# A change to a kernel

A Trainium2 kernel in Tile. Each change is traced through the code before it is run; then its result is given, and at the end why.

## The inputs

From the reference program:

~~~python
D_MODEL = 1024
BATCH = 1
SEQ = 256
DEPTH = 2
GRID_W = 64
CTX_LEN = 256
CHUNK = 64
GLA_HEADS = 4
GLA_DK = 64
GLA_DV = 128
GLA_GATE_RANK = 16
GLA_GATE_TAU = 16.0
ATT_Q_HEADS = 8
ATT_KV_HEADS = 2
ATT_HEAD_DIM = 64
ATT_GROUP = ATT_Q_HEADS // ATT_KV_HEADS
ROPE_AXIS_DIM = ATT_HEAD_DIM // 2
ROPE_THETA = 10000.0
Q_BLOCK = 128
HGRN_HEADS = 8
HGRN_DF = 128
HGRN_DV = D_MODEL // HGRN_HEADS
D_FF = ((8 * D_MODEL + 3 * 256 - 1) // (3 * 256)) * 256
EVEN_SIZES = (GLA_HEADS * GLA_DK, GLA_HEADS * GLA_DK, GLA_HEADS * GLA_DV, GLA_HEADS * GLA_DV, 2 * GLA_GATE_RANK,
              ATT_Q_HEADS * ATT_HEAD_DIM, ATT_KV_HEADS * ATT_HEAD_DIM, ATT_KV_HEADS * ATT_HEAD_DIM)
ODD_SIZES = (HGRN_HEADS * HGRN_DF,) * 3 + (HGRN_HEADS * HGRN_DV,) * 2
EVEN_MIX = GLA_HEADS * GLA_DV + ATT_Q_HEADS * ATT_HEAD_DIM
ODD_MIX = HGRN_HEADS * HGRN_DV
N_EVEN = (DEPTH + 1) // 2
N_ODD = DEPTH // 2
EPS = 1e-6
ADA_CHUNKS = 6
H_A = 8
Q_LORA = 256
KV_LORA = 128
NOPE_DIM = 64
def setup_inputs(seed=0):
    out = dict(first_inputs(seed))
    for name, value in second_inputs(seed + 1).items():
        if name != "x":
            out[name + "_2"] = value
    return out
def setup_inputs(seed=0):
    import zlib
    import numpy as np
    out = dict(_drawn_inputs(seed))
    spreads = {}
    factors = {'norm_post_mix': 3.748,
     'norm_pre_ffn': 3.39,
     'norm_post_ffn': 4.23,
     'gla_b_gate': 8.0,
     'gla_out_norm': 5.585,
     'att_q_norm': 8.0,
     'att_k_norm': 8.0,
     'hgrn_lower_bounds': 8.0,
     'hgrn_out_norm': 6.597,
     'norm1_g_2': 8.0,
     'norm2_g_2': 6.705,
     'mla_q_norm_g_2': 8.0,
     'mla_w_uq_2': 4.082,
     'mla_kv_norm_g_2': 8.0,
     'mla_qn_g_2': 8.0,
     'mla_kn_g_2': 8.0,
     's5_a_re_f_2': 64.0,
     's5_a_im_f_2': 59.496,
     's5_b_re_f_2': 64.0,
     's5_b_im_f_2': 64.0,
     's5_c_re_f_2': 64.0,
     's5_c_im_f_2': 64.0,
     's5_log_dt_f_2': 64.0,
     's5_a_re_b_2': 64.0,
     's5_a_im_b_2': 59.832,
     's5_b_re_b_2': 64.0,
     's5_b_im_b_2': 64.0,
     's5_c_re_b_2': 64.0,
     's5_c_im_b_2': 64.0,
     's5_log_dt_b_2': 64.0}
    for name, (base, spread) in spreads.items():
        noise = np.random.default_rng([zlib.crc32(name.encode()), seed]).standard_normal(out[name].shape)
        drawn = base * np.exp(spread * noise) if base else spread * noise
        out[name] = jnp.asarray(drawn.astype(out[name].dtype))
    for name, factor in factors.items():
        out[name] = (out[name] * factor).astype(out[name].dtype)
    return out
~~~

## The kernel

This version passes the check below. Parts that the changes do not touch are left out, as marked.

~~~python
from contextlib import ExitStack
import numpy as np
import concourse.bass as bass
import concourse.tile as tile
from concourse import mybir
F32 = mybir.dt.float32
F32R = mybir.dt.float32r
I32 = mybir.dt.int32
AF = mybir.ActivationFunctionType
ALU = mybir.AluOpType
AX = mybir.AxisListType
PSUM = bass.MemoryType.PSUM
P = 128
# ... lines 14 to 21 left out
PACK = (("cc1", (8, 2)), ("cc2", (8, 2)), ("ident", (128,)), ("selmod", (8,)), ("sel4", (1,)),
        ("hsel", (2,)), ("perm32", (128,)), ("perm16", (32,)), ("blk64", (128,)), ("gains1", (2, 4, 8)),
# ... lines 24 to 29 left out
def in_turn(streams):
    streams = list(streams)
    while streams:
        for g in list(streams):
            if next(g, True) is None:
                yield
            else:
                streams.remove(g)
class Squares:
    def __init__(self, K, N, kt, rows, tag):
        self.K, self.N, self.kt, self.rows, self.tag, self.k, self.ps = K, N, kt, rows, tag, 0, None
    def add(self, src):
# ... lines 42 to 45 left out
        sq = K.sm.tile([P, 512], F32, tag="sq", name=K.n("sq"), bufs=2)
        K.nc.scalar.activation(sq[:rows, :N], src, AF.Square)
        j = k % 4
        K.nc.tensor.matmul(self.ps[32 * j:32 * j + 32, :N], K.ones[:rows, :32], sq[:rows, :N], start=k < 4,
                           stop=k + 4 >= self.kt, skip_group_check=True)
    def rstd(self):
        K, nc, N = self.K, self.K.nc, self.N
        used = 32 * min(self.kt, 4)
        cp = K.sm.tile([P, 512], F32, tag="nt", name=K.n("cp"), bufs=3)
        nc.vector.tensor_copy(cp[:used, :N], self.ps[:used, :N])
        nt = N // P
        p2 = K.psum(self.tag)
        for t in range(nt):
            nc.tensor.matmul(p2[:, t:t + 1], cp[:used, t * P:(t + 1) * P], K.sel4[:used], start=True, stop=True)
        r = K.sm.tile([P, 4], F32, tag="rs", name=K.n("rs"))
        K.rstd_rows(p2[:, :nt], self.kt * self.rows, nt, r[:, :nt])
        bc = K.psum(self.tag)
        for t in range(nt):
            nc.tensor.matmul(bc[:, t * P:(t + 1) * P], r[:, t:t + 1].to_broadcast([P, P]), K.ident,
                             start=True, stop=True)
        return bc
class Kern:
    def __init__(self, tc, A, ctx, dbg=None):
# ... lines 69 to 72 left out
        self.wp = ep(name="wp", bufs=3)
        self.mp = ep(name="mp", bufs=2)
        self.dr = ep(name="dr", bufs=1, space=bass.MemoryType.DRAM)
        self.Xp = ep(name="Xp", bufs=2)
        self.sm = ep(name="sm", bufs=4)
        self.ps = ep(name="ps", bufs=1, space=PSUM)
# ... lines 79 to 89 left out
    def n(self, s):
        self.uid += 1
        return f"{s}_{self.uid}"
    BANKS = {"pm": 1, "pl": 3, "pa": 2, "pb": 2}
    def psum(self, tag):
        return self.ps.tile([P, 512], F32, tag=tag, name=self.n(tag), bufs=self.BANKS[tag])
# ... lines 96 to 112 left out
    def split(self, raw, nk, C, eng=0):
        nc = self.nc
        hi = self.wp.tile([P, nk, C], F32R, tag="hi", name=self.n("hi"), bufs=3)
# ... lines 116 to 120 left out
        mm = self.nc.tensor.matmul
# ... lines 122 to 127 left out
    def linear_fm(self, *a, **k):
        for _ in self.linear_steps(*a, **k):
            pass
    def linear_steps(self, Wd, X, N, consume, xoff=0, kx=0, first=0, tick=False, ends=False):
        nt, _, nk, M = Wd.shape
        ks = [(k, kx + k) for k in range(nk)]
        def weights(c):
            raw = self.wp.tile([P, nk, M], F32, tag="raw", name=self.n("raw"), bufs=4)
# ... lines 136 to 140 left out
        for c in range(tail):
# ... lines 142 to 151 left out
            yield
        if tail < nt:
            ws = [weights(c) for c in range(tail, nt)]
            pss = [self.psum("pl") for _ in ws]
# ... lines 156 to 159 left out
    def linear_tm(self, Wd, X, ntt, consume):
        mm = self.nc.tensor.matmul
        nch, parts, _, nk, C = Wd.shape
        last = parts * nk - 1
        for c in range(nch):
            pss = [self.psum(t) for t in ("pl", "pl", "pl", "pa")[:ntt]]
            for h in range(parts):
                raw = self.wp.tile([P, nk, C], F32, tag="raw", name=self.n("raw"), bufs=4)
# ... lines 168 to 189 left out
    def mods_group(self, s, W, l, g, out, b, pool, bufs):
        nc = self.nc
        ps = self.psum("pm")
        for k in range(KT):
            for h in range(2):
                raw = pool.tile([P, 1024], F32, tag="mraw", name=self.n("mraw"), bufs=bufs)
# ... lines 196 to 200 left out
        cp = self.sm.tile([P, 512], F32, tag="sq", name=self.n("modcp"), bufs=2)
        nc.scalar.copy(cp, ps)
        p2 = self.psum("pm")
        for q in range(4):
            nc.tensor.matmul(p2[:, q * 8:(q + 1) * 8], cp[:, q * P:(q + 1) * P], self.selmod, start=True, stop=True)
        nc.vector.tensor_tensor(
            out[:, :, 2 * g:2 * g + 2, :].rearrange("p v c (jl q) -> p v (c jl) q", q=4),
            p2[:, :32].rearrange("p (q v j) -> p v j q", q=4, v=2),
            b[:, 16 * g:16 * g + 16].rearrange("p (j q) -> p j q", q=4)[:, None, :, :].to_broadcast([P, 2, 4, 4]),
            ALU.add)
    def rstd_rows(self, ss_tok, n, width, out):
        v = self.nc.vector
        ms = self.sm.tile([P, width], F32, tag=f"ms{width}", name=self.n("ms"), bufs=3)
        v.tensor_scalar(ms, ss_tok, 1.0 / n, EPS, ALU.mult, ALU.add)
        y = self.sm.tile([P, width], F32, tag=f"ms{width}", name=self.n("ms"), bufs=3)
        v.tensor_scalar(y.bitcast(I32), ms.bitcast(I32), -0.5, float(0x5F3759DF), ALU.mult, ALU.add)
        t = self.sm.tile([P, width], F32, tag=f"ms{width}", name=self.n("ms"), bufs=3)
        for i in range(3):
            v.tensor_tensor(t, y, y, ALU.mult)
            v.scalar_tensor_tensor(t, t, -0.5, ms, ALU.mult, ALU.mult)
            v.scalar_tensor_tensor(out if i == 2 else y, t, 1.5, y, ALU.add, ALU.mult)
    def rms_bc(self, src, N, kt=KT, rows=P, tag="pa"):
# ... lines 223 to 226 left out
    def squares(self, segs):
        return [Squares(self, b - a, KT, P, tag) for (v, a, b), tag in zip(segs, ("pa", "pb"))]
    def vecA(self, scale, gain, tag):
        t = self.sm.tile([P, 2, KT], F32, tag="vecA", name=self.n("vecA"))
        self.nc.vector.scalar_tensor_tensor(t, scale, 1.0, gain[:, None, :].to_broadcast([P, 2, KT]),
                                            ALU.add, ALU.mult)
        return t
    def vecP(self, m, gain):
        t = self.sm.tile([P, 2, KT], F32, tag="vecA", name=self.n("vecP"))
        self.nc.vector.tensor_tensor(t, m, gain[:, None, :].to_broadcast([P, 2, KT]), ALU.mult)
# ... lines 237 to 241 left out
    def norm_tiles(self, N):
        return [self.Xp.tile([P, KT, N], F32R, tag="X", name=self.n("X")) for _ in range(2)]
# ... lines 244 to 252 left out
    def norm_parts(self, X, x, Av, shift, segs, accs):
        nc = self.nc
        hi, lo = X
        for (v, a, b), bc in zip(segs, [acc.rstd() for acc in accs]):
            n = b - a
            for k in range(KT):
                t = self.sm.tile([P, 512], F32, tag="nt", name=self.n("nt"), bufs=3)[:, :n]
# ... lines 260 to 267 left out
    def residual_rms(self, x, y, Pv, segs, accs):
        nc = self.nc
        new = self.squares(segs)
        for (v, a, b), bc, acc2 in zip(segs, [acc.rstd() for acc in accs], new):
            n = b - a
            for k in range(KT):
                t = self.sm.tile([P, 512], F32, tag="nt", name=self.n("nt"), bufs=3)[:, :n]
# ... lines 275 to 278 left out
    def gated_readout_rows(self, ps_o, h, gain, pool, ss):
        nc = self.nc
        sq = self.sm.tile([P, 512], F32, tag="sq", name=self.n("sq"), bufs=2)
        n = ps_o.shape[1]
        nc.scalar.activation(sq[:, :n], ps_o, AF.Square)
        for tt in range(n // P):
            nc.tensor.matmul(ss[:, 2 * tt + h:2 * tt + h + 1], sq[:, tt * P:(tt + 1) * P], self.ones[:, :1],
# ... lines 286 to 292 left out
    def even_mixer(self, X, mix):
        nc, A = self.nc, self.A
        mm = nc.tensor.matmul
# ... lines 296 to 300 left out
        zp = self.psum("pa")
        for tt in range(4):
            mm(zp[:32, tt * P:(tt + 1) * P], V[:, tt, 640:672], self.ident, start=True, stop=True)
# ... lines 304 to 309 left out
        for t in range(2):
            a = mix.tile([P, 2, 512], F32, tag="g4", name=self.n("gla_a"), bufs=8)
            ab = mix.tile([P, 2, 512], F32, tag="g4", name=self.n("gla_ab"), bufs=8)
            for d in range(2):
                lp = self.psum("pa")
# ... lines 315 to 323 left out
        K2 = [mix.tile([P, 2, 512], F32, tag="g4", name=self.n("K2"), bufs=8) for _ in range(2)]
        Q2 = [mix.tile([P, 2, 512], F32, tag="g4", name=self.n("Q2"), bufs=8) for _ in range(2)]
        qd = [mix.tile([P, 512], F32, tag="qd", name=self.n("qd"), bufs=2) for _ in range(2)]
# ... lines 327 to 329 left out
        ss = self.psum("pb")
        gains = self.even_gains
        def consume(i, ps, *_):
# ... lines 333 to 340 left out
            elif i < 9:
                sq = self.sm.tile([P, 512], F32, tag="sq", name=self.n("sq"), bufs=2)
                nc.scalar.activation(sq, ps, AF.Square)
                j = 8 if i == 4 else 2 * (i - 5)
                for tt in range(4):
                    mm(ss[:, 10 * tt + j:10 * tt + j + 2], sq[:, tt * P:(tt + 1) * P], self.hsel, start=True, stop=True)
# ... lines 347 to 352 left out
        tiles = self.linear_steps(A["ew_fm"], X, 512, consume)
        for _ in range(4):
            next(tiles)
        M = []
        gla = in_turn([self.gla(t, ga[t], K2[t], Q2[t], qd[t], V, sog, gains, M, mix) for t in range(2)])
        for _ in tiles:
            next(gla)
        M += [self.Xp.tile([P, KT, 512], F32R, tag="X", name=self.n("M")) for _ in range(2)]
        for _ in in_turn([gla, self.gqa(qa, kg, ss, V, M, mix)]):
# ... lines 362 to 368 left out
    def gla(self, t, a, K2, Q2, qd, V, sog, gains, M, mix):
        nc = self.nc
        mm = nc.tensor.matmul
# ... lines 372 to 376 left out
        for h in range(2):
            ps = self.psum("pa")
# ... lines 379 to 383 left out
        for lev in range(7):
# ... lines 385 to 392 left out
            for h in range(2):
                ps = self.psum("pa")
# ... lines 395 to 397 left out
                nc.vector.copy_predicated(S[:, h].rearrange("p (t i) -> p t i", t=4),
                                          self.masks[:, lev, None, :].to_broadcast([P, 4, P]),
# ... lines 400 to 402 left out
            t2 = mix.tile([P, 2, nb], F32, tag=f"tot{t}_{lev}", name=self.n("tot"))
# ... lines 404 to 406 left out
            yield
        S128 = g4("S128")
        for h in range(2):
            ps = self.psum("pa")
# ... lines 411 to 420 left out
        for h in range(2):
            ps = self.psum("pa")
# ... lines 423 to 429 left out
        yield
        ss = self.psum("pa")
        oS = []
        for h in range(2):
            po = self.psum("pa")
            vs = slice((2 * t + h) * P, (2 * t + h + 1) * P)
            for j in range(2):
                mm(po[:, 256:512], V[:, j, vs], S256[:, h, j * 256:(j + 1) * 256], start=j == 0, stop=False,
                   skip_group_check=True)
            for tt in (2, 3, 0, 1):
                o = po[:, tt * P:(tt + 1) * P]
# ... lines 441 to 443 left out
            self.dbg(f"gla_o{2 * t + h}", po)
            oS.append(self.gated_readout_rows(po, h, gains[:, 2:3], mix, ss))
        r = self.sm.tile([P, 8], F32, tag="rs16", name=self.n("rs"))
        self.rstd_rows(ss[:, :8], P, 8, r)
        for h in range(2):
            bc = self.psum("pa")
            for tt in range(4):
                mm(bc[:, tt * P:(tt + 1) * P], r[:, tt * 2 + h:tt * 2 + h + 1].to_broadcast([P, P]), self.ident,
# ... lines 452 to 460 left out
    def gqa(self, qa, kg, ss, V, M, mix):
        nc, A = self.nc, self.A
        mm = nc.tensor.matmul
        r = self.sm.tile([P, 4, 10], F32, tag="rs40", name=self.n("rs"), bufs=2)
        self.rstd_rows(ss[:, :40], 64, 40, r.rearrange("p t h -> p (t h)"))
        rq = self.sm.tile([P, 4, 10], F32, tag="rs40", name=self.n("rq"), bufs=2)
        nc.vector.tensor_scalar(rq, r, 0.125, None, ALU.mult)
        bc = self.psum("pb")
        for h in range(2):
            for tt in range(4):
                mm(bc[64 * h:64 * h + 64, tt * P:(tt + 1) * P], r[:, tt, 8 + h:9 + h].to_broadcast([P, 64]),
                   self.ident, start=True, stop=True, skip_group_check=True)
        nc.vector.tensor_tensor(kg, kg, bc, ALU.mult)
        kz = [mix.tile([P, 512], F32, tag=f"kz{h}", name=self.n("kz")) for h in range(2)]
        cs = mix.tile([P, 2, 256], F32, tag="rope", name=self.n("rope"))
        nc.sync.dma_start(cs, A["rope0"])
        def rope(x, outs):
            sw = self.psum("pb")
            mm(sw[:, :256], self.perm32, x, start=True, stop=True)
            t = self.sm.tile([P, 512], F32, tag="nt", name=self.n("nt"), bufs=3)
            nc.vector.tensor_tensor(t[:, :256], sw[:, :256], cs[:, 1], ALU.mult)
            nc.vector.tensor_tensor(x, x, cs[:, 0], ALU.mult)
            for o, rs in outs:
                nc.vector.tensor_tensor(o[rs], x[rs], t[rs, :256], ALU.add)
        for h in range(2):
            rs = slice(64 * h, 64 * h + 64)
            nc.gpsimd.memset(kz[h][64 - 64 * h:128 - 64 * h, :], 0.0)
            nc.gpsimd.tensor_copy(kz[h][rs, :256], kg[rs, :256])
        rope(kg[:, 256:512], [(kz[h][:, 256:512], slice(64 * h, 64 * h + 64)) for h in range(2)])
        for t in range(4):
            rope(qa[:, t, 256:512], [(qa[:, t, 256:512], slice(0, P))])
        yield
        def units():
            for t in range(4):
                yield from self.pair_units(
                    [(qa[:, t], kz[h], V, slice(512 + 64 * h, 576 + 64 * h),
                      lambda tt, t=t, h=h: rq[:, tt, 2 * t + h:2 * t + h + 1]) for h in range(2)],
                    lambda po, t=t: self.put_hl(po, M, 4 + t))
        yield from self.attend(units(), mix)
    def odd_mixer(self, X, mix):
# ... lines 501 to 523 left out
        def proj(p):
            al, ac, Kl, Kc, Q2 = g4("al"), g4("ac"), g4("Kl"), g4("Kc"), g4("Q2")
            q = mix.tile([P, 2, 256], F32, tag="q", name=self.n("q"), bufs=2)
            def consume(i, ps, *_):
                if i < 4:
                    h, d = i // 2, 1 - i % 2
                    hd = 2 * p + h
                    for neg in range(2):
                        s = self.sm.tile([P, 512], F32, tag="nt", name=self.n("sg"), bufs=3)
# ... lines 533 to 550 left out
        for p in range(2):
            for _ in self.hgrn_pair(p, *st.pop(p), V, sog, gain, mix):
                pass
            st[p + 2] = proj(p + 2)
        for _ in in_turn([self.hgrn_pair(p, *st.pop(p), V, sog, gain, mix) for p in (2, 3)]):
            pass
        self.dbg("hgrn_o", sog)
        M = [self.Xp.tile([P, KT, 256], F32R, tag="X", name=self.n("M")) for _ in range(2)]
# ... lines 559 to 562 left out
    def hgrn_pair(self, p, al, ac, Kl, Kc, Q2, q, V, sog, gain, mix):
        nc = self.nc
        mm = nc.tensor.matmul
# ... lines 566 to 571 left out
        ps = self.psum("pa")
# ... lines 573 to 581 left out
        for lev in range(8):
# ... lines 583 to 585 left out
            if lev < 7:
                KC = g2("KC").rearrange("p h n -> p (h n)")
                nc.scalar.copy(vw(KC, 0, [[2 * m, nb], [m, 2], [1, m]]), vw(Kl, 0, pat))
                ps = self.psum("pa")
# ... lines 590 to 592 left out
                nc.vector.copy_predicated(S.rearrange("p h (t i) -> p (h t) i", t=2),
                                          self.masks[:, lev, None, :].to_broadcast([P, 4, P]),
                                          ps.rearrange("p (t i) -> p t i", t=4))
                nc.vector.tensor_tensor(vw(Kl, 0, pat), vw(Kl, 0, pat), self.dyadic(m, DS, nb, tl, "k"), ALU.mult)
            else:
                S128 = g2("S128")
                ps = self.psum("pa")
# ... lines 600 to 616 left out
            yield
        ss = self.psum("pb")
        oS = []
        for h in range(2):
            ps = self.psum("pb")
# ... lines 622 to 628 left out
            po = self.psum("pa")
            vs = slice((2 * p + h) * P, (2 * p + h + 1) * P)
            for j in range(2):
                mm(po[:, :256], V[:, j, vs], S256[:, j * 256:(j + 1) * 256], start=j == 0, stop=False,
                   skip_group_check=True)
            for tt in range(2):
                ts = slice(tt * P, (tt + 1) * P)
                mm(po[:, ts], V[:, 2 + tt, vs], S[:, h, ts], start=False, stop=False, skip_group_check=True)
                mm(po[:, ts], V[:, 3 - tt, vs], S128[:, h, ts], start=False, stop=True, skip_group_check=True)
            oS.append(self.gated_readout_rows(po[:, :256], h, gain, mix, ss))
        r = self.sm.tile([P, 8], F32, tag="rs16", name=self.n("rs"))
        self.rstd_rows(ss[:, :4], P, 4, r[:, :4])
        for h in range(2):
            bc = self.psum("pb")
            for tt in range(2):
                mm(bc[:, tt * P:(tt + 1) * P], r[:, tt * 2 + h:tt * 2 + h + 1].to_broadcast([P, P]), self.ident,
# ... lines 645 to 648 left out
    def attend(self, units, mix):
        last = None
        for u in units:
# ... lines 652 to 655 left out
            yield
        self.attend_v(*last, mix)
    def attend_s(self, u, mix):
# ... lines 659 to 662 left out
        for tt in (2 * seg, 2 * seg + 1):
            ps = self.psum("pl")
            nc.tensor.matmul(ps[:, :nk], q[:, tt * P:(tt + 1) * P], k[:, :nk], start=True, stop=True)
            mx = self.sm.tile([P, 2], F32, tag="mx", name=self.n("mx"))
            nc.vector.tensor_reduce(mx[:, 0:1], ps[:, :nk], AX.X, ALU.max, negate=True)
            nc.vector.tensor_tensor(mx[:, 1:2], mx[:, 0:1], scale(tt), ALU.mult)
            Pm = mix.tile([P, 512], F32, tag="Pm", name=self.n("Pm"), bufs=4)
            sm = self.sm.tile([P, 2], F32, tag="smx", name=self.n("smx"))
            nc.scalar.activation(Pm[:, :nk], ps[:, :nk], AF.Exp, bias=mx[:, 1:2], scale=scale(tt),
                                 accum_out=sm[:, 0:1])
            nc.vector.reciprocal(sm[:, 1:2], sm[:, 0:1])
            nc.vector.tensor_scalar(Pm[:, :nk], Pm[:, :nk], sm[:, 1:2], None, ALU.mult)
            Ps.append(Pm)
        return Ps
    def attend_v(self, u, Ps, mix):
        nc = self.nc
        V, vcols, seg, o, after = u[2], u[3], u[4], u[6](), u[7]
        nk = (seg + 1) * 256
        for i in range(nk // 256):
            pt = self.psum("pl")
            for kk in range(2):
                for qt in range(2):
                    kb = 2 * i + kk
                    nc.tensor.transpose(pt[:, kk * 256 + qt * P:kk * 256 + qt * P + P],
                                        Ps[qt][:, kb * P:(kb + 1) * P], self.ident)
            PT = mix.tile([P, 512], F32, tag="PT", name=self.n("PT"), bufs=2)
            if i == 0:
                nc.scalar.copy(PT, pt)
            else:
                nc.vector.tensor_copy(PT, pt)
            for kk in range(2):
                kb = 2 * i + kk
                nc.tensor.matmul(o, V[:, kb, vcols], PT[:, kk * 256:(kk + 1) * 256], start=kb == 0,
                                 stop=kb == nk // P - 1, skip_group_check=True)
        if after is not None:
            after()
    def pair_units(self, heads, put, tag="pb"):
        hold = []
        def out(h, seg):
            if not hold:
                hold.append(self.psum(tag))
            return hold[0][64 * h:64 * h + 64, 256 * seg:256 * seg + 256]
        for h, (q, k, V, cols, scale) in enumerate(heads):
            for seg in range(2):
                yield (q, k, V, cols, seg, scale, lambda h=h, seg=seg: out(h, seg),
                       (lambda: put(hold[0])) if h == 1 and seg == 1 else None)
    def put_hl(self, src, M, i):
        nc = self.nc
        n = src.shape[1]
        nc.scalar.copy(M[0][:, i, :n], src)
        nc.vector.tensor_tensor(M[1][:, i, :n], src, f32(M[0][:, i, :n]), ALU.subtract)
    def scaled_hl(self, tiles, gain, bc, mix, tag):
        nc = self.nc
        kt = len(tiles)
        hi = mix.tile([P, kt, 512], F32R, tag=tag + "h", name=self.n(tag + "h"))
        lo = mix.tile([P, kt, 512], F32R, tag=tag + "l", name=self.n(tag + "l"))
        for k, t in enumerate(tiles):
            nc.vector.scalar_tensor_tensor(t, t, gain[:, k:k + 1], bc, ALU.mult, ALU.mult)
            nc.scalar.copy(hi[:, k], t)
            nc.vector.tensor_tensor(lo[:, k], t, f32(hi[:, k]), ALU.subtract)
        return hi, lo
    def mla_ret_mixer(self, X, mix):
        nc, A = self.nc, self.A
        mm = nc.tensor.matmul
        V2 = mix.tile([P, 4, 544], F32, tag="V2", name="V2")
        def put(c, tt, ps):
            nc.scalar.copy(V2[:, tt, c * 272:(c + 1) * 272], ps)
        gn = self.mla_gains
        cqs = [mix.tile([P, 512], F32, tag="cq", name=self.n("cq"), bufs=3) for _ in range(3)]
        def g8(name, rows=P):
            return mix.tile([rows, 4, 512], F32, tag="g8", name=self.n(name), bufs=5)
        rq, rk, srg = g8("rq"), g8("rk"), g8("srg")
        def consume(i, ps, *_):
            if i < 3:
                nc.scalar.copy(cqs[i], ps)
            elif i < 7:
                nc.scalar.copy(rq[:, i - 3], ps)
            elif i < 11:
                nc.scalar.mul(rk[:, i - 7], ps, 0.125)
            else:
                nc.scalar.activation(srg[:, i - 11], ps, AF.Silu)
        self.linear_fm(A["bw_fm"][:3], X, 512, consume)
        M = []
        mla = self.mla(cqs, V2, gn, M, mix)
        next(mla)
        self.linear_tm(A["bw_tm"], X, 4, put)
# ... lines 749 to 757 stand in the diff
        mm = nc.tensor.matmul
        bc = self.rms_bc(lambda k: cqs[k], 512, 2)
        cq = self.scaled_hl(cqs[:2], gn[:, 0:2], bc, mix, "cqn")
        bc = self.rms_bc(lambda k: cqs[2], 512, 1)
        ckv = self.scaled_hl(cqs[2:], gn[:, 2:3], bc, mix, "ckvn")
        Vm = mix.tile([P, 4, 512], F32, tag="Vm", name="Vm")
        raw = self.wp.tile([P, 1, 512], F32, tag="raw", name=self.n("raw"), bufs=4)
        nc.sync.dma_start(raw, A["mla_wv"])
        w = self.split(raw, 1, 512)
        for tt in range(4):
            ps = self.psum("pa")
            ts = slice(tt * P, (tt + 1) * P)
            mm(ps, ckv[0][:, 0, ts], w[0][:, 0], start=True, stop=False)
            mm(ps, ckv[0][:, 0, ts], w[1][:, 0], start=False, stop=False)
            mm(ps, ckv[1][:, 0, ts], w[0][:, 0], start=False, stop=True)
            nc.scalar.copy(Vm[:, tt], ps)
        yield
        kp = self.psum("pa")
        for tt in range(4):
            mm(kp[64:96, tt * P:(tt + 1) * P], V2[:, tt, 512:544], self.ident, start=True, stop=True,
               skip_group_check=True)
        sqk = [mix.tile([96, 512], F32, tag=f"sqk{i}", name=f"sqk{i}") for i in range(2)]
        for i in range(2):
            nc.scalar.activation(sqk[i][64:96], kp[64:96, :], AF.Square)
        krr = mix.tile([96, 512], F32, tag="krr", name="krr")
        cs = mix.tile([96, 2, 256], F32, tag="rope", name=self.n("rope"))
        nc.sync.dma_start(cs, A["rope1"])
        nc.scalar.activation(krr[64:96], kp[64:96, :], AF.Identity, scale=gn[64:96, 4:5])
        def rope(x):
            sw = self.psum("pa")
            mm(sw[64:96, :256], self.perm16[64:96, :], x[64:96], start=True, stop=True)
            t = self.sm.tile([P, 512], F32, tag="nt", name=self.n("nt"), bufs=3)
            nc.vector.tensor_tensor(t[64:96, :256], sw[64:96, :256], cs[64:96, 1], ALU.mult)
            nc.vector.tensor_tensor(x[64:96], x[64:96], cs[64:96, 0], ALU.mult)
            nc.vector.tensor_tensor(x[64:96], x[64:96], t[64:96, :256], ALU.add)
        rope(krr[:, 256:512])
# ... lines 794 to 800 stand in the diff
            rk_ = self.wp.tile([P, 1, 4 * 64], F32, tag="raw", name=self.n("raw"), bufs=4)
            nc.sync.dma_start(rk_, A["mla_wk"][g])
            wk = self.split(rk_, 1, 256)
            for j in range(4):
                ps = self.psum("pl")
                self.mm3(ps[:96, :], wq, cq, [(0, 0), (1, 1)], True, True, slice(96 * j, 96 * j + 96), slice(0, 512))
                sq = self.sm.tile([P, 512], F32, tag="sq", name=self.n("sq"), bufs=2)
                nc.scalar.activation(sq[:96], ps[:96, :], AF.Square)
                for tt in range(4):
                    mm(ss[:, 8 * tt + j:8 * tt + j + 1], sq[:96, tt * P:(tt + 1) * P], self.ones[:96, :1],
                       start=True, stop=True)
                nc.scalar.activation(q[:, j], ps[:96, :], AF.Identity, scale=gn[:96, 3:4])
                rope(q[:, j, 256:512])
                ps = self.psum("pl")
                self.mm3(ps[:64, :], wk, ckv, [(0, 0)], True, True, slice(64 * j, 64 * j + 64), slice(0, 512))
                nc.scalar.activation(sqk[j % 2][:64], ps[:64, :], AF.Square)
                for tt in range(4):
                    mm(ss[:, 8 * tt + 4 + j:8 * tt + 5 + j], sqk[j % 2][:, tt * P:(tt + 1) * P], self.ones[:96, :1],
                       start=True, stop=True)
                nc.scalar.activation(K[:64, j], ps[:64, :], AF.Identity, scale=gn[:64, 4:5])
            r = self.sm.tile([P, 4, 8], F32, tag="rs40", name=self.n("rs"), bufs=2)
            self.rstd_rows(ss[:, :32], 96, 32, r.rearrange("p t h -> p (t h)"))
            rs = self.sm.tile([P, 4, 4], F32, tag="rsq", name=self.n("rsq"), bufs=2)
            nc.vector.tensor_scalar(rs, r[:, :, 0:4], float(np.float32(96.0 ** -0.5)), None, ALU.mult)
            for j in range(4):
                bc = self.psum("pa")
                for tt in range(4):
                    mm(bc[:96, tt * P:(tt + 1) * P], r[:, tt, 4 + j:5 + j].to_broadcast([P, 96]), self.ident,
                       start=True, stop=True, skip_group_check=True)
                nc.vector.tensor_tensor(K[:64, j], K[:64, j], bc[:64, :], ALU.mult)
                nc.vector.tensor_tensor(K[64:96, j], krr[64:96], bc[64:96, :], ALU.mult)
            if g == 0:
                yield
            units = []
            for j2 in range(2):
                units += self.pair_units(
                    [(q[:, j], K[:, j], Vm, slice(256 * g + 64 * j, 256 * g + 64 * j + 64),
                      lambda tt, rs=rs, j=j: rs[:, tt, j:j + 1]) for j in (2 * j2, 2 * j2 + 1)],
                    lambda po, i=2 * g + j2: self.put_hl(po, M, i), "pa")
            yield from self.attend(units, mix)
    def retention(self, rq, rk, srg, V2, M, mix):
        nc, A = self.nc, self.A
        mm = nc.tensor.matmul
        raw = self.ret_lg
        x = mix.tile([P, 16], F32, tag="rt1", name="rt_x")
        nc.scalar.activation(x, raw, AF.Exp, scale=float(np.log(2.0)))
        lg = mix.tile([P, 16], F32, tag="rt2", name="rt_lg")
        nc.vector.tensor_scalar(lg, x, 1.0 / 14.0, 1.0 / 13.0, ALU.mult, ALU.add)
        for i in range(12, 0, -1):
            nc.vector.tensor_tensor(lg, lg, x, ALU.mult)
            nc.vector.tensor_scalar(lg, lg, 1.0 / i, None, ALU.add)
        nc.vector.scalar_tensor_tensor(lg, lg, -1.0, x, ALU.mult, ALU.mult)
        big = mix.tile([P, 16], F32, tag="rt3", name="rt_big")
        nc.scalar.activation(big, x, AF.Ln, scale=-1.0, bias=1.0)
        msk = mix.tile([P, 16], I32, tag="rt4", name="rt_msk")
        nc.vector.tensor_scalar(msk, x, 0.25, None, ALU.is_gt)
        nc.vector.copy_predicated(lg, msk, big)
        lgx = mix.tile([P, 2, 16], F32, tag="rt5", name="rt_lgx")
        nc.vector.tensor_scalar(lgx[:, 0], lg, 256.0, None, ALU.mult)
        nc.vector.tensor_scalar(lgx[:, 1], lg, -1.0, None, ALU.mult)
        dl = mix.tile([P, 3, 384], F32, tag="delta", name="delta")
        nc.sync.dma_start(dl[:, 0], A["delta"])
        nc.scalar.activation(dl[:, 1], dl[:, 0], AF.Relu)
        nc.scalar.activation(dl[:, 2], dl[:, 0], AF.Relu, scale=-1.0)
        cs = mix.tile([P, 2, 256], F32, tag="rope", name=self.n("rope"))
        nc.sync.dma_start(cs, A["rope2"])
        for w in (rq, rk):
            for t in range(4):
                xx = w[:, t, 256:512]
                sw = self.psum("pb")
                mm(sw[:, :256], self.perm32, xx, start=True, stop=True)
                tmp = self.sm.tile([P, 512], F32, tag="nt", name=self.n("nt"), bufs=3)
# ... lines 873 to 881 stand in the diff
                W = mix.tile([P, 2, 384], F32, tag="W", name=self.n("W"), bufs=2)
                W2 = mix.tile([P, 2, 384], F32, tag="W", name=self.n("W2"), bufs=2)
                f, b = slice(h, h + 1), slice(8 + h, 9 + h)
                nc.scalar.activation(W[:, 0], dl[:, 1], AF.Exp, scale=lg[:, f])
                nc.scalar.activation(W[:, 1], dl[:, 2], AF.Exp, scale=lg[:, b])
                nc.gpsimd.tensor_tensor(W[:, 0], W[:, 0], W[:, 1], ALU.mult)
                nc.scalar.activation(W2[:, 0], dl[:, 0], AF.Exp, scale=lg[:, f], bias=lgx[:, 0, f])
                nc.scalar.activation(W2[:, 1], dl[:, 0], AF.Exp, scale=lgx[:, 1, b], bias=lgx[:, 0, b])
                nc.gpsimd.tensor_tensor(W2[:, 0], W2[:, 0], W2[:, 1], ALU.add)
                for seg in range(2):
                    isl = slice(seg * 256, seg * 256 + 256)
                    o = po[r, isl]
                    jts = (0, 1) if seg == 0 else (2, 3, 0, 1)
                    for n, jp in enumerate((jts[i], jts[i + 1]) for i in range(0, len(jts), 2)):
                        ps = self.psum("pb")
                        for i, jt in enumerate(jp):
                            mm(ps[:, i * 256:(i + 1) * 256], rk[r, t, jt * P:(jt + 1) * P], rq[r, t, isl],
                               start=True, stop=True)
                        Sd = mix.tile([P, 2, 256], F32, tag="cq", name=self.n("Sd"), bufs=3)
                        w = W2 if seg == 1 and n == 1 else W
                        nc.vector.tensor_tensor(Sd, ps.rearrange("p (t i) -> p t i", t=2),
                                                vw(w, 128, [[-128, 2], [1, 256]]), ALU.mult)
# ... lines 904 to 927 stand in the diff
            self.put_hl(O[:, t], M, 4 + t)
    def s5_poles(self, pool, sc):
        nc, A = self.nc, self.A
        v, act = nc.vector, nc.scalar.activation
        cnt = [0]
        def t(dt=F32):
            cnt[0] += 1
            return pool.tile([P, 128], dt, tag=f"pp{cnt[0]}", name=self.n("pp"))
        def tt(a, b, op, out=None):
            o = t() if out is None else out
            v.tensor_tensor(o, a, b, op)
            return o
        def ts(a, s1, s2, o1, o2=ALU.bypass, out=None):
            o = t() if out is None else out
            v.tensor_scalar(o, a, s1, s2, o1, o2) if s2 is not None else v.tensor_scalar(o, a, s1, None, o1)
            return o
        par = pool.tile([P, 3, 128], F32, tag="par", name="s5par")
        nc.sync.dma_start(par, A["s5_par"])
        are, aim, ldt = par[:, 0], par[:, 1], par[:, 2]
        dt = ldt
        act(dt, ldt, AF.Exp)
        x = tt(dt, are, ALU.mult)
        y = tt(dt, aim, ALU.mult)
        e = t()
        act(e, x, AF.Exp)
        em = ts(x, 1.0 / 10, 1.0, ALU.mult, ALU.add)
        for i in range(9, 1, -1):
            tt(em, x, ALU.mult, em)
            ts(em, 1.0 / i, 1.0, ALU.mult, ALU.add, em)
        tt(em, x, ALU.mult, em)
        em2 = ts(e, -1.0, None, ALU.add)
        x2 = tt(x, x, ALU.mult)
        msk = t(I32)
        v.tensor_scalar(msk, x2, 0.09, None, ALU.is_gt)
        v.copy_predicated(em, msk, em2)
        k = ts(y, float(np.float32(1 / (2 * np.pi))), None, ALU.mult, out=x2)
        ts(k, 12582912.0, None, ALU.add, out=k)
        ts(k, -12582912.0, None, ALU.add, out=k)
        c1 = 6.28125
        c2 = float((np.float32(2 * np.pi - c1).view(np.int32) & np.int32(~0xFFF)).view(np.float32))
        c3 = float(np.float32(2 * np.pi - c1 - c2))
        for c in (c1, c2, c3):
            v.scalar_tensor_tensor(y, k, -c, y, ALU.mult, ALU.add)
        ts(y, 3.1415925, -3.1415925, ALU.min, ALU.max, y)
        sn, s2 = em2, t()
        act(sn, y, AF.Sin)
        act(s2, y, AF.Sin, scale=0.5)
        cm = tt(s2, s2, ALU.mult, s2)
        ts(cm, -2.0, None, ALU.mult, out=cm)
        co = ts(cm, 1.0, None, ALU.add, out=y)
        PG = pool.tile([P, 4, 9, 128], F32, tag="PG", name="PG")
        PW, G = [PG[:, i] for i in range(2)], [PG[:, 2 + i] for i in range(2)]
        tt(e, co, ALU.mult, PW[0][:, 1])
        tt(e, sn, ALU.mult, PW[1][:, 1])
        nr = tt(em, co, ALU.mult, em)
        tt(nr, cm, ALU.add, nr)
        ni = PW[1][:, 1]
        den = tt(are, are, ALU.mult, x)
        d2 = tt(aim, aim, ALU.mult, e)
        tt(den, d2, ALU.add, den)
        v.reciprocal(den, den)
        ph = [t(), t()]
        tt(nr, are, ALU.mult, ph[0])
        tt(ni, aim, ALU.mult, d2)
        tt(ph[0], d2, ALU.add, ph[0])
        tt(ph[0], den, ALU.mult, ph[0])
        tt(ni, are, ALU.mult, ph[1])
        tt(nr, aim, ALU.mult, d2)
        tt(ph[1], d2, ALU.subtract, ph[1])
        tt(ph[1], den, ALU.mult, ph[1])
        for i in range(2):
            v.memset(PW[i][:, 0], 1.0 - i)
        tm = pool.tile([P, 9, 128], F32, tag="tm", name="s5tm")
        def cmul(out, a, b, n):
            bb = [z[:, None, :].to_broadcast([P, n, 128]) for z in b]
            w = tm[:, :n]
            v.tensor_tensor(out[0], a[0], bb[0], ALU.mult)
            v.tensor_tensor(w, a[1], bb[1], ALU.mult)
            v.tensor_tensor(out[0], out[0], w, ALU.subtract)
            v.tensor_tensor(out[1], a[0], bb[1], ALU.mult)
# ... lines 1008 to 1012 left out
        lo, hi = slice(0, 64), slice(64, 128)
# ... lines 1014 to 1029 left out
    def s5_weights(self, pool, sc):
# ... lines 1031 to 1034 left out
        for ch in range(16):
# ... lines 1036 to 1038 left out
            BB, CA, CB = (w[:, o:o + 128].rearrange("p (d g h) -> p d g h", d=2, g=4) for o in (160, 288, 416))
            Dd = w[:, 544:560]
            kp = self.psum("pb")
            for d in range(2):
# ... lines 1043 to 1045 left out
                bs = [x[:, d, :4, None, :].to_broadcast([P, 4, 8, 16]) for x in (BA, BB)]
                Wt = [pool.tile([P, 4, 8, 16], F32, tag="Wt", name=self.n("Wt"), bufs=2) for _ in range(2)]
# ... lines 1048 to 1050 left out
                ps = self.psum("pa")
                for g in range(4):
                    nc.tensor.transpose(ps[:, g * P:(g + 1) * P], Wt[0][:, g].rearrange("p s h -> p (s h)"),
                                        self.ident)
# ... lines 1055 to 1059 left out
                cs = [x[:, d, :, None, :].to_broadcast([P, 4, 9, 16]) for x in (CA, CB)]
                Ec = [pool.tile([P, 4, 9, 16], F32, tag="Ec", name=self.n("Ec"), bufs=3) for _ in range(2)]
                for i in range(2):
                    nc.gpsimd.tensor_tensor(Ec[i], ff[i], cs[i], ALU.mult)
# ... lines 1064 to 1072 left out
                if d == 0:
                    yield
# ... lines 1075 to 1081 left out
            yield
    def s5_u(self, x, Av, shift, segs, sc, accs):
# ... lines 1084 to 1088 left out
        for (v, a, b), bc in zip(segs, bcs):
            for k in range(KT):
                t = self.sm.tile([P, 512], F32, tag="nt", name=self.n("nt"), bufs=3)[:, :b - a]
# ... lines 1092 to 1101 left out
    def s5(self, U, sc, wpool, mix):
        nc = self.nc
        mm = nc.tensor.matmul
# ... lines 1105 to 1113 left out
        py = [self.psum(t) for t in ("pl", "pl", "pl", "pb")]
        lo, hi = slice(0, 64), slice(64, 128)
        for q in range(16):
            w = weights(sc["wv"][q].rearrange("p g d n -> p g (d n)"), "wv")
            ps = self.psum("pa")
# ... lines 1119 to 1122 left out
            VT = self.sm.tile([P, 512], F32, tag="sq", name=self.n("VT"), bufs=2)
            nc.scalar.copy(VT, ps)
            ps = self.psum("pb")
            for i in range(2):
                for d in range(2):
                    nc.tensor.transpose(ps[:, (2 * d + i) * P:(2 * d + i + 1) * P],
                                        VT[:, (2 * i + d) * P:(2 * i + d + 1) * P], self.ident)
# ... lines 1130 to 1132 left out
            w = self.wp.tile([P, 8, 128], F32, tag="raw", name=self.n("wT"), bufs=4)
# ... lines 1134 to 1158 left out
        for i, (tt, (g0, g1)) in enumerate(zip(both, ((0, 18), (18, 64)))):
# ... lines 1160 to 1180 left out
        M = [self.Xp.tile([P, KT, LAT], F32R, tag="X", name=self.n("M")) for _ in range(2)]
        for hf in range(2):
            for b in range(2):
                ps = self.psum("pa")
                for t in range(4):
                    nc.tensor.transpose(ps[:, t * P:(t + 1) * P],
                                        G[:, 4 * b + t, 8 * hf:8 * hf + 8].rearrange("p q h -> p (q h)"), self.ident)
# ... lines 1188 to 1197 left out
    def ffn(self, X, N, Wu, Wd, kind, y, pool, hbufs=12, after=None, between=None):
# ... lines 1199 to 1201 left out
        for b, wd in enumerate(Wd):
# ... lines 1203 to 1205 left out
            def consume(i, ps, *_):
                if kind == "swiglu":
                    if i % 2 == 0:
                        s = self.sm.tile([P, 512], F32, tag="nt", name=self.n("sg"), bufs=3)
# ... lines 1210 to 1214 left out
                else:
                    s = self.sm.tile([P, 512], F32, tag="nt", name=self.n("sg"), bufs=3)
# ... lines 1217 to 1236 left out
def body(tc, A, out, dbg=None):
    with ExitStack() as ctx:
# ... lines 1239 to 1257 left out
        with tc.tile_pool(name="mix0", bufs=1) as mix:
            M = K.even_mixer(X, mix)
# ... lines 1260 to 1284 left out
        with tc.tile_pool(name="mix1", bufs=1) as mix:
# ... lines 1286 to 1288 left out
            M = K.odd_mixer(X, mix)
        with tc.tile_pool(name="in2", bufs=1) as xp:
# ... lines 1291 to 1295 left out
            with tc.tile_pool(name="ffn1", bufs=1) as fp:
# ... lines 1297 to 1306 left out
                accc = Squares(K, CTX, KT, P, "pb")
# ... lines 1308 to 1324 left out
def second(K, tc, xd, s2, sc, m0, X, out):
    nc, A = K.nc, K.A
    g = K.gains2
    with tc.tile_pool(name="mix2", bufs=1) as mix:
        M = K.mla_ret_mixer(X, mix)
        K.dbg("M2", M[0])
    with tc.tile_pool(name="s5w", bufs=1) as wpool:
# ... lines 1332 to 1359 left out
        with tc.tile_pool(name="mix3", bufs=1) as mix:
            M = K.s5(U, sc, wpool, mix)
    with tc.tile_pool(name="ffn3", bufs=1) as fp:
# ... lines 1363 to 1366 left out
        def glu(i, ps, *_):
            if i % 2 == 0:
                sg = K.sm.tile([P, 512], F32, tag="nt", name=K.n("sg"), bufs=3)
# ... lines 1370 to 1382 left out
        def after(k, *_):
# ... lines 1384 to 1390 left out
def _tiles(W, cols=None, rows=None):
    W = np.asarray(W)
    if rows is not None:
        W = W[rows]
    if cols is not None:
        W = W[:, cols]
# ... lines 1397 to 1400 left out
def prep(i):
    f = np.float32
    A = {}
    A["ident"] = np.eye(P, dtype=f)
# ... lines 1405 to 1415 left out
    A["hsel"] = hs
# ... lines 1417 to 1428 left out
    W = np.asarray(i["even_w_in"])[0]
# ... lines 1430 to 1453 left out
    W = np.asarray(i["odd_w_in"])[0]
# ... lines 1455 to 1476 left out
    W = np.asarray(i["w_in_2"])[0]
# ... lines 1478 to 1507 left out
    get = lambda n: np.stack([np.asarray(i[f"s5_{n}_{d}_2"])[0] for d in "fb"])
# ... lines 1509 to 1535 left out
    A["pack"] = np.concatenate([A.pop(n).reshape(P, -1) for n, _ in PACK], 1)
# ... lines 1537 to 1549 left out
~~~

## The check

Each version is built for the chip and then run in the instruction-level simulator with its race detector on. The run must end, and the outputs must be finite and agree with the reference within bounds. A version can fail by a data race, a semaphore race, a deadlock, NaN or inf, wrong values, a read of memory that it has not written, or a refusal by the build. The simulator fills memory that was never written with NaN and refuses most reads of bytes that still belong to an earlier tile. Tile gives a tile its slot at its first write; tiles of one tag take their slots in the order in which the code first writes them, while other ready work may be reordered; a deadlock over slots is found when the kernel is built.

## Change 1, to the kernel above

~~~diff
--- before.py
+++ after.py
@@ -749,9 +749,8 @@
         next(mla)
         self.linear_fm(A["bw_fm"][3:], X, 512, consume, first=3)
         M += [self.Xp.tile([P, KT, 512], F32R, tag="X", name=self.n("M")) for _ in range(2)]
-        for _ in mla:
+        for _ in in_turn([mla, self.retention(rq, rk, srg, V2, M, mix)]):
             pass
-        self.retention(rq, rk, srg, V2, M, mix)
         return M
     def mla(self, cqs, V2, gn, M, mix):
         nc, A = self.nc, self.A
@@ -794,7 +793,7 @@
         for g in range(2):
             q = mix.tile([96, 4, 512], F32, tag="g8", name=self.n("q"), bufs=5)
             K = mix.tile([96, 4, 512], F32, tag="g8", name=self.n("K"), bufs=5)
-            ss = self.psum("pm")
+            ss = self.psum("pa")
             rq_ = self.wp.tile([P, 2, 4 * 96], F32, tag="raw", name=self.n("raw"), bufs=4)
             nc.sync.dma_start(rq_, A["mla_wq"][g])
             wq = self.split(rq_, 2, 384)
@@ -873,9 +872,10 @@
                 nc.vector.tensor_tensor(tmp[:, :256], sw[:, :256], cs[:, 1], ALU.mult)
                 nc.vector.tensor_tensor(xx, xx, cs[:, 0], ALU.mult)
                 nc.vector.tensor_tensor(xx, xx, tmp[:, :256], ALU.add)
+        yield
         O = rq
         for t in range(4):
-            po = self.psum("pb")
+            po = self.psum("pm")
             for hh in range(2):
                 h = 2 * t + hh
                 r = slice(64 * hh, 64 * hh + 64)
@@ -904,24 +904,23 @@
                         for i, jt in enumerate(jp):
                             mm(o, V2[:, jt, 64 * h:64 * h + 64], Sd[:, i], start=n == 0 and i == 0,
                                stop=2 * n + i == len(jts) - 1, skip_group_check=True)
+                        yield
             nc.scalar.copy(O[:, t], po)
             mean = self.psum("pb")
             mm(mean, self.blk64, O[:, t], start=True, stop=True)
             nc.vector.tensor_tensor(O[:, t], O[:, t], mean, ALU.subtract)
-        p2 = self.psum("pb")
-        for t in range(4):
             sq = self.sm.tile([P, 512], F32, tag="sq", name=self.n("sq"), bufs=2)
             nc.scalar.activation(sq, O[:, t], AF.Square)
+            p2 = self.psum("pb")
             for tt in range(4):
-                mm(p2[:, tt * 8 + 2 * t:tt * 8 + 2 * t + 2], sq[:, tt * P:(tt + 1) * P], self.hsel, start=True, stop=True)
-        r = self.sm.tile([P, 4, 8], F32, tag="rs40", name=self.n("rs"), bufs=2)
-        self.rstd_rows(p2[:, :32], 64, 32, r.rearrange("p t h -> p (t h)"))
-        for t in range(4):
+                mm(p2[:, 2 * tt:2 * tt + 2], sq[:, tt * P:(tt + 1) * P], self.hsel, start=True, stop=True)
+            rs = self.sm.tile([P, 8], F32, tag="rs16", name=self.n("rs"))
+            self.rstd_rows(p2[:, :8], 64, 8, rs)
             bc = self.psum("pb")
             for h in range(2):
                 for tt in range(4):
                     mm(bc[64 * h:64 * h + 64, tt * P:(tt + 1) * P],
-                       r[:, tt, 2 * t + h:2 * t + h + 1].to_broadcast([P, 64]), self.ident, start=True, stop=True,
+                       rs[:, 2 * tt + h:2 * tt + h + 1].to_broadcast([P, 64]), self.ident, start=True, stop=True,
                        skip_group_check=True)
             nc.vector.tensor_tensor(O[:, t], O[:, t], bc, ALU.mult)
             nc.gpsimd.tensor_tensor(O[:, t], O[:, t], srg[:, t], ALU.mult)
~~~

### Trace

1. The diff, hunk by hunk.
 - Hunk 1, `mla_ret_mixer`: `retention` no longer runs after `mla` is drained; both go through `in_turn([mla, self.retention(...)])`. All tags they share (`mix`, `sm`) now interleave.
 - Hunk 2, `mla`: `ss` moves from tag `pm` (1 bank) to `pa` (2 banks).
 - Hunk 3, `retention`: a `yield` after the rope loops over `rq`, `rk`; `po` moves from `pb` to `pm`.
 - Hunk 4, `retention`: a `yield` per pair of key tiles. The final norm is now per `t`: `p2` holds 8 columns, `rs` is a `[P, 8]` tile under `rs16` in place of `rs40`, and the `rstd_rows` width goes from 32 to 8.

2. How the generators are driven. `next(mla)` first runs to the `yield` after `Vm`. The second `next(mla)` runs `kp`, `sqk`, `krr`, `cs`, `rope(krr[:, 256:512])`, then g=0 up to `if g == 0: yield`. `linear_fm(A["bw_fm"][3:], ...)` then fills `rq`, `rk`, `srg`. In `in_turn`, `next(g, True) is None` holds for a bare yield, so the streams alternate with `mla` first. The g=0 `units` list has 2 × 4 = 8 units, and `attend` yields once per unit, so turns 1 to 8 of `mla` are g=0 attention and turn 9 finishes it and enters g=1. `retention` in its turn 1 runs from its start through both rope loops to the new `yield`. Hence all of `retention`'s setup is written in code order before any of `mla`'s g=1.

3. PSUM tag `pa` (hunk 2). Is there room for `ss` alongside `rope`'s `sw`? `ss` is held over the j loop while each `sw = self.psum("pa")` is freed by `nc.vector.tensor_tensor(t[64:96, :256], sw..., cs..., ALU.mult)`. That is one held tile and one cycling tile in 2 banks. After `rstd_rows(ss[:, :32], ...)`, `ss` is released; `bc` takes 4 successive tiles, each freed by the two `K` multiplications. During attention only `hold[0]` is in `pa`. `retention` uses no `pa`. Two banks suffice. The 32 columns `8 * tt + j` and `8 * tt + 4 + j` are all written before being read.

4. PSUM tags `pm` and `pb` (hunks 3 and 4). `po` holds the single `pm` bank for one `t` and is released by `nc.scalar.copy(O[:, t], po)`; the next `po` is first written only afterwards. `ss` of `mla` has left `pm`. In `pb`, `sw`, `ps`, `mean`, `p2` and `bc` are each short lived and belong to `retention` alone here. Accumulation in `po`: `start=n == 0 and i == 0` opens segment 0 of a head, which finishes before segment 1 opens, and the two heads are on partitions 0–63 and 64–127, different quadrants. The Trainium skill's PSUM page says a first matmul clears bits over the bank × the quadrants it writes, so no open group is cleared. This closes.

5. The indices of hunk 4. `p2[:, 2 * tt:2 * tt + 2]` takes the 2 columns of `hsel`; for tt = 0, 1, 3 that is 0–1, 2–3, 6–7. The read `rs[:, 2 * tt + h:2 * tt + h + 1]` matches. `rstd_rows(p2[:, :8], 64, 8, rs)` writes all 8 columns. `ms8` and `rs16` already exist through `gla`, so space does not grow. `M` is written in columns 0–3 by `mla` (2·g + j2) and 4–7 by `retention` (4 + t), disjoint.

6. The `mix` tag `g8`, 5 slots: `rq`, `rk`, `srg`, then `q`, `K` of g=0, five in all. `q` and `K` of g=1 wait for the g=0 pair, whose readers precede them and do not depend on `retention`. Tag `cq`, 3 slots: `cqs` were last read in `scaled_hl`, before `Sd` is first written. Both close.

7. The `mix` tag `rope`. `mla` has `cs = mix.tile([96, 2, 256], F32, tag="rope", ...)` and `retention` has `cs = mix.tile([P, 2, 256], F32, tag="rope", ...)`. Neither gives `bufs`, and the pool is opened with `bufs=1` in `second`, so they share one slot. Is `mla`'s `cs` dead when `retention`'s is first written? Its readers are inside `rope`: `cs[64:96, 1]` and `cs[64:96, 0]`. `rope(q[:, j, 256:512])` runs for j = 0..3 in g=0 and again in g=1. By step 2, g=1 is written at turn 9 of `mla`, while `nc.sync.dma_start(cs, A["rope2"])` is written in turn 1 of `retention`. Before the change `mla` was drained first, so the slot was free. Now the DMA of `rope2` must wait for the release of `mla`'s `cs`, which depends on all its accessors, the g=1 ropes included.

8. Can that wait resolve by the g=1 work being taken ahead? Other ready work may be reordered, so the question is whether g=1 needs anything ordered behind `retention`. Tag `nt` in `sm` has 3 slots and is used by both ropes. In `retention`, `tmp` is tag `nt`, first written by `nc.vector.tensor_tensor(tmp[:, :256], sw[:, :256], cs[:, 1], ALU.mult)`, which needs the `rope2` data. In g=1, `t` is tag `nt`, first written by `nc.vector.tensor_tensor(t[64:96, :256], sw[64:96, :256], cs[64:96, 1], ALU.mult)`. Tiles of one tag are first written in code order, so g=1's `t` comes after all eight `tmp` of `retention`.

9. The cycle: the `rope2` DMA waits for the `rope` slot; the slot waits for the g=1 rope instructions on `mla`'s `cs`; their `t` waits for `retention`'s `tmp` of tag `nt`; `tmp` waits for the `rope2` DMA. No arm depends on timing.

10. A second arm through `sq`. `retention` yields 2 × 3 = 6 times in t=0, in its turns 2 to 7, and its turn 8 writes `sq` for t=0. `mla`'s g=1 `sq` is written in turn 9, so it too stands behind a tile that needs the rotated `rq`, `rk`. Even before its rope, g=1 is stuck behind `retention`.

11. Weighing. The banks, indices, accumulation flags and `M` columns hold. The one-slot `rope` tag has two overlapping lives, and the orders of tags `nt` and `sq` turn that overlap into a closed circle of waits. It is certain on every schedule. A stale read of `cs` is excluded, because the slot is not handed over before its last reader. The forecast is a deadlock over slots, found when the kernel is built.

Verdict before the run: it deadlocks (chance of passing: 4 in 100).

### Result

The version deadlocked.

~~~text
DeadlockException: Deadlock detected!
Tile mraw_2966_16320 (needed by I-16321, InstDMACopy from kernel.py::196) is waiting for a slot of tag 'mraw' of pool 'mp' (bufs=2); all of that tag's slots are held by mraw_2964_16312, mraw_2965_16316.
Tile rope_2553_14569 (needed by I-14570, InstDMACopy from kernel.py::865) is waiting for a slot of tag 'rope' of pool 'mix2' (bufs=1); all of that tag's slots are held by rope_2454_13861.
Tile W_2624_14786 (needed by I-14788, InstActivation from kernel.py::885) is waiting for a slot of tag 'W' of pool 'mix2' (bufs=2); all of that tag's slots are held by W2_2583_14651, W_2582_14650.
Tile hi_2889_15796 (needed by I-15798, InstTensorCopy from kernel.py::117) is waiting for a slot of tag 'hi' of pool 'wp' (bufs=3); all of that tag's slots are held by hi_2686_14992, hi_2689_14998, hi_2881_15731.
Tile pb_2558_14583 (needed by I-14584, InstMatmult from kernel.py::870) is waiting for a slot of tag 'pb' of pool 'ps' (bufs=2); all of that tag's slots are held by pb_2554_14571, pb_2556_14577.
Tile raw_2912_15998 (needed by I-15999, InstDMACopy from kernel.py::136) is waiting for a slot of tag 'raw' of pool 'wp' (bufs=4); all of that tag's slots are held by raw_2888_15794, raw_2894_15857, raw_2900_15920, raw_2906_15959.
Tile pl_2700_15052 (needed by I-15053, InstMatmult from kernel.py::125) is waiting for a slot of tag 'pl' of pool 'ps' (bufs=3); all of that tag's slots are held by pl_2691_15002, pl_2695_15022, pl_2696_15032.
If the tiles on a line above must be live at the same time, raise bufs= for their tag or give some of them another tag.
  line 1544, in kernel: with tile.TileContext(nc) as tc:
~~~

## Trying a fix

Steps 7 to 9 found it: rope_2553_14569 is the `rope2` table of `retention`, and rope_2454_13861, holding the one slot of `mix2`, is the table of `mla`. Tag `W`, two slots, serves `retention` alone and is idle until its rotations end, so it can carry the table.

~~~diff
--- before.py
+++ after.py
@@ -862,5 +862,5 @@
         nc.scalar.activation(dl[:, 1], dl[:, 0], AF.Relu)
         nc.scalar.activation(dl[:, 2], dl[:, 0], AF.Relu, scale=-1.0)
-        cs = mix.tile([P, 2, 256], F32, tag="rope", name=self.n("rope"))
+        cs = mix.tile([P, 2, 256], F32, tag="W", name=self.n("rope"), bufs=2)
         nc.sync.dma_start(cs, A["rope2"])
         for w in (rq, rk):
~~~

The `rope2` load now takes a free slot of `W`. The first `W` takes the other, and `W2` waits only for the eight rotations, which need nothing of g=1. The table needs 2048 bytes per partition inside a 3072-byte slot, so `mix2` does not grow. `nt`, `sq` and `g8` then wait only on earlier work. The remaining risk is a second fault in the interleaving that the deadlock hid. Chance of passing: 89 in 100.

The patched version passed the check.

The pass confirms that moving the `rope2` table to tag `W` cures the deadlock and that the deadlock hid no second fault that the check finds; the patched version was not run on a chip. "holding the one slot of `mix2`" should read the one slot of tag `rope` in `mix2`. "is idle until its rotations end" is true of the code order only: the first `W` and `W2` read `dl`, `lg` and `lgx`, not the rotated tiles, and the message shows W_2582_14650 and W2_2583_14651 holding both slots while the `rope2` load still waited. The patch gives up that overlap: the first `W2` now waits for the rotations. `bufs=2` on the two `rope` tiles is another place to mend, at 2048 bytes more per partition; it was not run.

## Why change 1 failed

The rule that decides the case comes from the check's description: a tile gets its slot at its first write, and tiles of one tag are first written in code order. Work of g=1 may therefore be taken early, but not past the earlier `nt` and `sq` tiles of `retention`. Before the change, draining `mla` ahead of the call to `retention` put the last read of its `cs` before the `rope2` load.

On a chip. The build stops while the instructions are being ordered, so no program exists and nothing reaches a chip.

The trace in hindsight. Steps 7 to 9 decided it and hold: one `rope` slot, the `cs` of `mla` read again in g=1, and `nt` first written in code order. The message shows the slot wait directly; it lists neither `nt` nor `sq`, so the return arms of steps 8 and 10 rest on code order. Recounted: 2 × 4 = 8 units per g, g=1 entered at turn 9, 2 × 3 = 6 yields per `t`, 2 × 4 = 8 `tmp` tiles. The `sq` order of step 10 stands unaltered in the patched version and is harmless there once `rope2` can land. The moves in `pa`, `pm` and `pb` and the new `rs` indices of steps 3 to 5 passed together in that run, and none was tested alone.

To carry over. When two streams that ran one after the other are interleaved, list every tag both use and, for each tag whose slots can all be held at once, check whether the first stream still uses its tile after the second, in code order, first writes one that needs that slot. Then see whether those late uses stand behind the second stream, through the first-write order of another shared tag, through its slots or through data.
